# Start-up and tail rescheduling of the trunk kernel: split gain load, softmax step order in the vector engine, earlier conversions, final norm shared by two engines

A Trainium2 kernel in raw Bass, reviewed for correctness before it was run.

## The reference

~~~python
import jax, jax.numpy as jnp
from jax import lax
import numpy as np
D_MODEL = 2048
BATCH = 1
SEQ = 256
DEPTH = 2
N_MIXERS = 2
HEAD_DIM = 128
N_ATTN_HEADS = 12
ATTN_WIDTH = N_ATTN_HEADS * HEAD_DIM
Q_LORA = 512
KV_LORA = 256
IDX_HEADS = 16
IDX_DIM = 64
TOPK_MAX = 256
Q_BLOCK = 128
POOL_WINDOWS = (2, 4, 8, 16)
N_POOL_GROUPS = len(POOL_WINDOWS)
POOL_WIDTH = 1536
POOL_GROUP = POOL_WIDTH // N_POOL_GROUPS
N_MEM = 256
N_MEM_HEADS = 4
MEM_WIDTH = N_MEM_HEADS * HEAD_DIM
MIX_WIDTH = ATTN_WIDTH + MEM_WIDTH
D_FF = -(-8 * D_MODEL // (3 * 256)) * 256
ATTN_SPLITS = (Q_LORA, KV_LORA, IDX_DIM, IDX_HEADS, MEM_WIDTH)
ATTN_IN = sum(ATTN_SPLITS)
POOL_IN = POOL_WIDTH + MEM_WIDTH
N_ATTN_LAYERS = (DEPTH + 1) // 2
N_POOL_LAYERS = DEPTH // 2
EPS = 1e-6
kernel_name = "dsa_pool_hybrid_trunk"
def rmsnorm(x, g):
    xf = x.astype(jnp.float32)
    y = xf * lax.rsqrt(jnp.mean(xf * xf, axis=-1, keepdims=True) + EPS)
    return (y * g.astype(jnp.float32)).astype(x.dtype)
def layernorm(x, g, b):
    xf = x.astype(jnp.float32)
    mu = jnp.mean(xf, axis=-1, keepdims=True)
    var = jnp.mean(jnp.square(xf - mu), axis=-1, keepdims=True)
    y = (xf - mu) * lax.rsqrt(var + EPS)
    return (y * g.astype(jnp.float32) + b.astype(jnp.float32)).astype(x.dtype)
def split_cols(a, sizes):
    offs = np.cumsum(sizes)[:-1].tolist()
    return jnp.split(a, offs, axis=-1)
def dsa_mixer(h, w_in, q_norm, kv_norm, w_uq, w_uk, w_uv, w_idx_uq, idx_k_norm, idx_k_bias):
    B, T, _ = h.shape
    c_q, c_kv, k_idx, w_idx, q_mem = split_cols(h @ w_in, ATTN_SPLITS)
    c_q = rmsnorm(c_q, q_norm)
    c_kv = rmsnorm(c_kv, kv_norm)
    k_idx = layernorm(k_idx, idx_k_norm, idx_k_bias)
    q = (c_q @ w_uq).reshape(B, T, N_ATTN_HEADS, HEAD_DIM)
    q_abs = jnp.einsum('bthd,hcd->bthc', q, w_uk)
    q_idx = (c_q @ w_idx_uq).reshape(B, T, IDX_HEADS, IDX_DIM)
    w_idx = w_idx * (IDX_HEADS ** -0.5 * IDX_DIM ** -0.5)
    k_top = min(TOPK_MAX, T // 4)
    n_blk = T // Q_BLOCK
    key_pos = jnp.arange(T)
    scale = HEAD_DIM ** -0.5
    def block(i):
        t0 = i * Q_BLOCK
        qi = lax.dynamic_slice_in_dim(q_idx, t0, Q_BLOCK, 1)
        wi = lax.dynamic_slice_in_dim(w_idx, t0, Q_BLOCK, 1)
        qa = lax.dynamic_slice_in_dim(q_abs, t0, Q_BLOCK, 1)
        qpos = t0 + jnp.arange(Q_BLOCK)
        s = jax.nn.relu(jnp.einsum('bqhd,bsd->bqhs', qi, k_idx))
        score = jnp.einsum('bqh,bqhs->bqs', wi, s).astype(jnp.float32)
        causal = key_pos[None, :] <= qpos[:, None]
        score = jnp.where(causal[None], score, -jnp.inf)
        _, sel = lax.top_k(score, k_top)
        valid = sel <= qpos[None, :, None]
        c_sel = jax.vmap(lambda c, ix: c[ix])(c_kv, sel)
        logits = jnp.einsum('bqhc,bqkc->bqhk', qa, c_sel).astype(jnp.float32) * scale
        logits = jnp.where(valid[:, :, None, :], logits, -jnp.inf)
        p = jax.nn.softmax(logits, axis=-1).astype(c_sel.dtype)
        return jnp.einsum('bqhk,bqkc->bqhc', p, c_sel)
    o_lat = lax.map(block, jnp.arange(n_blk))
    o_lat = o_lat.transpose(1, 0, 2, 3, 4).reshape(B, T, N_ATTN_HEADS, KV_LORA)
    o = jnp.einsum('bthc,hcd->bthd', o_lat, w_uv).reshape(B, T, ATTN_WIDTH)
    return o, q_mem
def pool_mixer(h, w_in, w_group, scale):
    B, T, _ = h.shape
    proj = h @ w_in
    u, q_mem = proj[..., :POOL_WIDTH], proj[..., POOL_WIDTH:]
    uf = u.astype(jnp.float32)
    cs = jnp.concatenate([jnp.zeros((B, 1, POOL_WIDTH), jnp.float32), jnp.cumsum(uf, axis=1)], axis=1)
    pos = jnp.arange(T)
    outs = []
    for g, w in enumerate(POOL_WINDOWS):
        sl = slice(g * POOL_GROUP, (g + 1) * POOL_GROUP)
        seg = cs[..., sl]
        start = jnp.maximum(pos + 1 - w, 0)
        total = jnp.take(seg, pos + 1, axis=1) - jnp.take(seg, start, axis=1)
        cnt = (pos + 1 - start).astype(jnp.float32)
        outs.append(total / cnt[None, :, None] - uf[..., sl])
    y = jnp.stack(outs, axis=2).astype(u.dtype)
    y = jnp.einsum('btgc,gcd->btgd', y, w_group).reshape(B, T, POOL_WIDTH) * scale
    return y, q_mem
def mem_attend(q_mem, mem_k, mem_v):
    B, T = q_mem.shape[:2]
    logits = jnp.einsum('bthd,bnhd->bhtn', q_mem, mem_k).astype(jnp.float32) * HEAD_DIM ** -0.5
    p = jax.nn.softmax(logits, axis=-1).astype(mem_v.dtype)
    return jnp.einsum('bhtn,bnhd->bthd', p, mem_v).reshape(B, T, MEM_WIDTH)
def setup_inputs(seed: int = 0) -> dict:
    key = jax.random.key(seed)
    ks = iter(jax.random.split(key, 32))
    def nrm(shape, fan_in):
        return jax.random.normal(next(ks), shape, jnp.float32) * fan_in ** -0.5
    def gain(shape):
        return 1.0 + 0.1 * jax.random.normal(next(ks), shape, jnp.float32)
    return {
        "x": jax.random.normal(next(ks), (BATCH, SEQ, D_MODEL), jnp.float32),
        "mem": jax.random.normal(next(ks), (BATCH, N_MEM, D_MODEL), jnp.float32),
        "mixer_norm": gain((DEPTH, D_MODEL)),
        "ffn_norm": gain((DEPTH, D_MODEL)),
        "final_norm": gain((D_MODEL,)),
        "mem_norm": gain((D_MODEL,)),
        "w_mem_kv": nrm((DEPTH, D_MODEL, 2 * MEM_WIDTH), D_MODEL),
        "w_out": nrm((DEPTH, MIX_WIDTH, D_MODEL), MIX_WIDTH),
        "w_gate": nrm((DEPTH, D_MODEL, D_FF), D_MODEL),
        "w_up": nrm((DEPTH, D_MODEL, D_FF), D_MODEL),
        "w_down": nrm((DEPTH, D_FF, D_MODEL), D_FF),
        "w_in_attn": nrm((N_ATTN_LAYERS, D_MODEL, ATTN_IN), D_MODEL),
        "q_norm": gain((N_ATTN_LAYERS, Q_LORA)),
        "kv_norm": gain((N_ATTN_LAYERS, KV_LORA)),
        "w_uq": nrm((N_ATTN_LAYERS, Q_LORA, ATTN_WIDTH), Q_LORA),
        "w_uk": nrm((N_ATTN_LAYERS, N_ATTN_HEADS, KV_LORA, HEAD_DIM), HEAD_DIM),
        "w_uv": nrm((N_ATTN_LAYERS, N_ATTN_HEADS, KV_LORA, HEAD_DIM), KV_LORA),
        "w_idx_uq": nrm((N_ATTN_LAYERS, Q_LORA, IDX_HEADS * IDX_DIM), Q_LORA),
        "idx_k_norm": gain((N_ATTN_LAYERS, IDX_DIM)),
        "idx_k_bias": 0.02 * jax.random.normal(next(ks), (N_ATTN_LAYERS, IDX_DIM), jnp.float32),
        "w_in_pool": nrm((N_POOL_LAYERS, D_MODEL, POOL_IN), D_MODEL),
        "w_pool_group": nrm((N_POOL_LAYERS, N_POOL_GROUPS, POOL_GROUP, POOL_GROUP), POOL_GROUP),
        "pool_scale": gain((N_POOL_LAYERS, POOL_WIDTH)),
    }
def reference(x, mem, mixer_norm, ffn_norm, final_norm, mem_norm, w_mem_kv, w_out, w_gate, w_up, w_down,
              w_in_attn, q_norm, kv_norm, w_uq, w_uk, w_uv, w_idx_uq, idx_k_norm, idx_k_bias,
              w_in_pool, w_pool_group, pool_scale):
    B, T, _ = x.shape
    mem_n = rmsnorm(mem, mem_norm)
    for i in range(DEPTH):
        h = rmsnorm(x, mixer_norm[i])
        j = i // N_MIXERS
        if i % N_MIXERS == 0:
            y, q_mem = dsa_mixer(h, w_in_attn[j], q_norm[j], kv_norm[j], w_uq[j], w_uk[j], w_uv[j],
                                 w_idx_uq[j], idx_k_norm[j], idx_k_bias[j])
        else:
            y, q_mem = pool_mixer(h, w_in_pool[j], w_pool_group[j], pool_scale[j])
        kv = mem_n @ w_mem_kv[i]
        mk = kv[..., :MEM_WIDTH].reshape(B, N_MEM, N_MEM_HEADS, HEAD_DIM)
        mv = kv[..., MEM_WIDTH:].reshape(B, N_MEM, N_MEM_HEADS, HEAD_DIM)
        m = mem_attend(q_mem.reshape(B, T, N_MEM_HEADS, HEAD_DIM), mk, mv)
        x = x + jnp.concatenate([y, m], axis=-1) @ w_out[i]
        h = rmsnorm(x, ffn_norm[i])
        x = x + (jax.nn.silu(h @ w_gate[i]) * (h @ w_up[i])) @ w_down[i]
    return rmsnorm(x, final_norm)
_drawn_inputs = setup_inputs
def setup_inputs(seed=0):
    import zlib
    import numpy as np
    out = dict(_drawn_inputs(seed))
    spreads = {}
    factors = {'mem_norm': 5.353, 'idx_k_bias': 3.301}
    for name, (base, spread) in spreads.items():
        noise = np.random.default_rng([zlib.crc32(name.encode()), seed]).standard_normal(out[name].shape)
        drawn = base * np.exp(spread * noise) if base else spread * noise
        out[name] = __import__('jax').numpy.asarray(drawn.astype(out[name].dtype))
    for name, factor in factors.items():
        out[name] = (out[name] * factor).astype(out[name].dtype)
    return out
~~~

## The kernel before

This version passed the check below.

Parts that the change does not touch are left out, as marked.

~~~python
from contextlib import ExitStack
import concourse.bass as bass
from concourse import mybir
F32 = mybir.dt.float32
F32R = mybir.dt.float32r
ACT = mybir.ActivationFunctionType
ALU = mybir.AluOpType
AX = mybir.AxisListType
P = 128
NW = 512
RING = 4
AHEAD = 3
NBANK = 4
EPS = 1e-6
LAG_P, LAG_O = 2, 3
SLOTS = LAG_P + 1
MASKED = -1.0e30
NONCAUSAL = -1.0e38
TAKEN = -3.0e38
TAKEN_BELOW = -2.0e38
def trunk(nc, x, mem, mixer_norm, ffn_norm, final_norm, mem_norm, w_mem_kv, w_out, w_gate, w_up, w_down,
          w_in_attn, q_norm, kv_norm, w_uq, w_uk, w_uv, w_idx_uq, idx_k_norm, idx_k_bias,
          w_in_pool, w_pool_group, pool_scale, out):
    _, T, D = x.shape
    TT = T // P
    KD = D // P
    DFF = w_gate.shape[2]
    KF = DFF // P
    LAYERS = w_out.shape[0]
    NH, KVL, HD = w_uk.shape[1:]
    QL = q_norm.shape[1]
    KQ, KC = QL // P, KVL // P
    ID = idx_k_norm.shape[1]
    IH = w_idx_uq.shape[2] // ID
    MW = w_mem_kv.shape[2] // 2
    MH = MW // HD
    PW = pool_scale.shape[1]
    NG, PG = w_pool_group.shape[1], w_pool_group.shape[2]
    KG = PG // P
    TOPK = min(256, T // 4)
    ATTN_IN = w_in_attn.shape[2]
    C_KV, C_KI, C_WI, C_QM = QL, QL + KVL, QL + KVL + ID, QL + KVL + ID + IH
    SCALE = HD ** -0.5
    assert TT == 2 and HD == P and MW == NW and QL == NW and 2 * ID == P and T == 2 * P and LAYERS == 2
    assert C_QM + MW == ATTN_IN
    FFN_IT = DFF // NW
    CT_D, CT_F, CT_Q = KD // 2, KF // 2, KQ // 2
    KPC = NW // P
    TILE, CHUNK = {}, {}
    LAST = []
# ... lines 51 to 58 left out
    TILES = tiles
    X_CHUNKS = {"out0": 0, "down0": 4, "out1": 8, "down1": 12}
    HEADS = {"mem0": [(False, h) for h in range(MH)], "self0": [(True, h) for h in range(NH)],
             "mem1": [(False, h) for h in range(MH)]}
    HEADS_BEFORE = {"mem0": 0, "self0": MH, "mem1": MH + NH}
    JOB, TR = {}, {}
# ... lines 65 to 81 left out
    MEM_STEPS = MH + LAG_O
# ... lines 83 to 110 left out
    def kt_of(is_self, h):
        return h if is_self else NH + h
    def spans(is_self):
        return ((0, P), (P, P + T)) if is_self else ((0, T), (T, 2 * T))
    SPAN = P + T
    IN1_ORDER = [3, 0, 1, 2]
    with ExitStack() as ctx:
        def sb(name, shape, dt=F32):
            return ctx.enter_context(nc.sbuf_tensor(name, shape, dt))
        def sem(name):
            return ctx.enter_context(nc.semaphore(name))
        xres = sb("xres", [P, TT, D])
        raw = sb("raw", [P, RING, 2, NW])
        whi = sb("whi", [P, RING, 2, NW], F32R)
        wlo = sb("wlo", [P, RING, 2, NW], F32R)
        stage = sb("stage", [P, TT, NW])
        mk1T = sb("mk1T", [P, MH, T])
        mv1 = sb("mv1", [P, TT, MW])
        ident = sb("ident", [P, P])
        GROWS = dict(mix=0, ffn=LAYERS * KD, mem=2 * LAYERS * KD, q=(2 * LAYERS + 1) * KD)
        GROWS["kv"] = GROWS["q"] + KQ
        GROWS["pool"] = GROWS["kv"] + KC
        GROWS["ki"] = GROWS["pool"] + PW // P
        GROWS["kb"] = GROWS["ki"] + 1
        NGR = GROWS["kb"] + 1
        assert NGR <= P
        grow = sb("grow", [NGR, P])
        gain = sb("gain", [P, NGR])
        ssq = sb("ssq", [P, 9, TT, 4])
        rstd = sb("rstd", [P, 9, TT])
        gsc = sb("gsc", [P, 4, TT])
        ksum = sb("ksum", [P, TT])
        kmean = sb("kmean", [P, TT])
        widx = sb("widx", [P, TT, IH])
        max8 = sb("max8", [P, TT, 8])
        lmax = sb("lmax", [P, SLOTS, TT])
        lsum = sb("lsum", [P, SLOTS, TT])
        linv = sb("linv", [P, SLOTS, TT])
        def gcol(name, k):
            return gain[:, GROWS[name] + k:GROWS[name] + k + 1]
        def place(off, name, shape, dt=F32):
            with ExitStack() as s:
                if off:
                    s.enter_context(nc.sbuf_tensor(f"pad_{name}", [P, off // 4], F32))
                return s.enter_context(nc.sbuf_tensor(name, shape, dt))
        KB = 1024
        H = 0
# ... lines 158 to 164 left out
        M = H + 32 * KB
# ... lines 166 to 197 left out
        psum = ctx.enter_context(nc.psum_tensor("psum", [P, 4 + NBANK, NW], F32))
# ... lines 199 to 203 left out
        taken = [sem("takenA"), sem("takenB")]
        job_done = sem("job_done")
        emptied = [sem(f"emptied{b}") for b in range(NBANK)]
        tr_hi = sem("tr_hi")
        mem_in = [sem(f"mem_in{q}") for q in range(4)]
        x_in = sem("x_in")
        gains_in = sem("gains_in")
        gains_T = sem("gains_T")
        gains_ready = sem("gains_ready")
        ukv_in = sem("ukv_in")
        wg_in = sem("wg_in")
        gfin_in = sem("gfin_in")
        ident_ready = sem("ident_ready")
        ssq_ready = sem("ssq_ready")
# ... lines 218 to 227 left out
        lg_ready = sem("lg_ready")
        exp_done = sem("exp_done")
        p_ready = sem("p_ready")
        counts_ready = sem("counts_ready")
        rcnt_ready = sem("rcnt_ready")
        bands_ready = sem("bands_ready")
        out_piece = sem("out_piece")
        out_done = sem("out_done")
        MEM, X0, CQ, CKV, KIDX, F0, X1, F1, FIN = range(9)
        FFN_NORM = (F0, F1)
        GAIN_LOADS = 10
        def fp(ap):
            return ap.bitcast(F32)
        def wait_chunk(eng, c):
            eng.wait_ge(tile_used, LAST[c] + 1)
        def wait_taken(eng, c):
            eng.wait_ge(taken[c % 2], c // 2 + 1)
# ... lines 245 to 260 left out
        LG = {"mem0": lg_mem, "self0": lg, "mem1": lg}
        PT = {"mem0": pT_mem, "self0": stage, "mem1": stage}
        block = ctx.enter_context(nc.Block())
        @block.sync
        def _(sp):
            memv = mem.rearrange("b (t p) d -> p (b t) d", p=P)
            for q in range(4):
                sp.dma_start(memt[:, :, q * NW:(q + 1) * NW], memv[:, :, q * NW:(q + 1) * NW]).then_inc(mem_in[q], 16)
            def load(w, k, cols, t, more=0):
                if t >= RING:
                    sp.wait_ge(lo_ready, more + (t - RING + 1))
                src = w.rearrange("(k p) n -> p k n", p=P)[:, 2 * k:2 * k + 2, cols]
                sp.dma_start(raw[:, t % RING, :, 0:src.shape[2]], src).then_inc(raw_in[t % RING], 16)
            def product(name, w, per, starts):
                for n, c0 in enumerate(starts):
# ... lines 276 to 283 left out
            for k in range(2 * CT_D):
                if k == RING:
                    sp.dma_start(xres[:, :, :], x.rearrange("b (t p) d -> p (b t) d", p=P)).then_inc(x_in, 16)
                load(w_mem_kv[0], k % CT_D, slice(k // CT_D * NW, (k // CT_D + 1) * NW), TILE["mem0"] + k)
            product("mem1", w_mem_kv[1], CT_D, (0, NW))
# ... lines 289 to 291 left out
            for layer in range(LAYERS):
                if layer:
                    product("in1", w_in_pool[0], CT_D, [n * NW for n in IN1_ORDER])
                product_loop(f"out{layer}", w_out[layer], CT_D)
                with sp.Fori(0, FFN_IT) as i:
                    for half, w in ((0, w_gate), (1, w_up)):
                        for k in range(CT_D):
                            load(w[layer], k, bass.ds(i * NW, NW), TILE[f"ffn{layer}"] + half * CT_D + k, i * (2 * CT_D))
                product_loop(f"down{layer}", w_down[layer], CT_F)
            sp.wait_ge(tile_used, TILE["down1"])
            sp.dma_start(gfin[:, :], final_norm.partition_broadcast(P)).then_inc(gfin_in, 16)
            outv = out.rearrange("b (t p) d -> p (b t) d", p=P)
            for piece in range(2 * TT):
                sp.wait_ge(out_piece, piece + 1)
                tt, c0 = piece // 2, piece % 2 * (D // 2)
                sp.dma_start(outv[:, tt, c0:c0 + D // 2], xres[:, tt, c0:c0 + D // 2]).then_inc(out_done, 16)
            sp.wait_ge(out_done, 16 * 2 * TT)
        @block.gpsimd
        def _(pool):
            seq = [0]
            def step(ins):
                seq[0] += 1
# ... lines 314 to 319 left out
            def rstd_of(n, width, parts):
# ... lines 321 to 329 left out
                step(pool.tensor_scalar(sq, sq, -0.5, 1.5, ALU.mult, ALU.add))
                pool.tensor_tensor(rstd[:, n, :], est, sq, ALU.mult).then_inc(rstd_ready, 1)
                pool.wait_ge(rstd_ready, n + 1)
            pool.wait_ge(ssq_ready, MEM + 1)
            rstd_of(MEM, D, 4)
# ... lines 335 to 341 left out
            rstd_of(KIDX, ID, 1)
            pool.wait_ge(tile_used, TILE["idx"])
            for ct in range(KC):
                pool.dma_start(uk[:, ct, :, :], w_uk[0, :, ct * P:(ct + 1) * P, :].rearrange("h c d -> c h d")).then_inc(ukv_in, 16)
                pool.dma_start(uv[:, ct, :, :], w_uv[0, :, ct * P:(ct + 1) * P, :].rearrange("h c d -> c h d")).then_inc(ukv_in, 16)
            pool.wait_ge(scored, TT * IH)
            for qb, (a, b) in enumerate(spans(True)):
                pool.affine_select(out=work[:, a:b], in_=acc[:, a:b], compare_op=ALU.is_ge, fill=NONCAUSAL,
                                   base=qb * P, pattern=[[-1, b - a]], channel_multiplier=1).then_inc(causal, 1)
            for qb, (a, b) in enumerate(spans(True)):
                pool.wait_ge(mask_raw, qb + 1)
                pool.affine_select(out=maskb[:, a:b], in_=maskb[:, a:b], compare_op=ALU.is_ge, fill=MASKED,
                                   base=qb * P, pattern=[[-1, b - a]], channel_multiplier=1).then_inc(causal, 1)
            wait_taken(pool, CHUNK["out0"] + 3)
            rstd_of(F0, D, 4)
            pool.wait_ge(tile_used, TILE["in1"])
            for g in range(NG):
                pool.dma_start(wg[:, g, :, :], w_pool_group[0, g].rearrange("(k p) d -> p k d", p=P)).then_inc(wg_in, 16)
# ... lines 360 to 362 left out
            step(pool.iota(counts, pattern=[[1, T]], base=1, channel_multiplier=0))
            pool.tensor_copy(rcnt[:, :], counts).then_inc(counts_ready, 1)
            pool.wait_ge(rcnt_ready, 1)
            for g in range(NG):
                win = 2 ** (g + 1)
                step(pool.tensor_scalar(bandA[:, g, :], rcnt[:, :], 1.0 / win, None, ALU.max))
                step(pool.memset(bandC[:, g, :], 1.0 / win))
                for band, width in ((bandA, T), (bandC, P)):
                    step(pool.affine_select(out=band[:, g, :], in_=band[:, g, :], compare_op=ALU.is_ge, fill=0.0,
                                            base=0, pattern=[[1, width]], channel_multiplier=-1))
                    step(pool.affine_select(out=band[:, g, :], in_=band[:, g, :], compare_op=ALU.is_ge, fill=0.0,
                                            base=win - 1, pattern=[[-1, width]], channel_multiplier=1))
                    pool.tensor_tensor(band[:, g, 0:P], band[:, g, 0:P], ident[:, :], ALU.subtract).then_inc(bands_ready, 1)
            wait_taken(pool, CHUNK["out1"] + 3)
            rstd_of(F1, D, 4)
            wait_taken(pool, CHUNK["down1"] + 3)
            rstd_of(FIN, D, 4)
        @block.scalar
        def _(act):
            def convert(t, more=0):
                s, w = t % RING, tile_width(t)
                act.wait_ge(raw_in[s], more * (16 // RING) + 16 * (t // RING + 1))
                if t >= RING:
                    act.wait_ge(tile_used, more + (t - RING + 1))
                act.activation(whi[:, s, :, 0:w], raw[:, s, :, 0:w], ACT.Copy).then_inc(hi_ready, 1)
            nxt = [0]
            def convert_until(end):
                while nxt[0] < min(end, TILES):
                    convert(nxt[0])
                    nxt[0] += 1
            def convert_for(c, n):
                convert_until(first(c) + n + AHEAD)
            def hi_of(name, n, dst, scale):
                wait_job(act, name, n)
                act.activation(dst, bank_of(name, n)[:, 0:T], ACT.Copy, scale=scale).then_inc(tr_hi, 1)
            def squares(src, junk, norm, part):
                for tt in range(TT):
                    ins = act.activation(junk(tt), src(tt), ACT.Square, accum_out=ssq[:, norm, tt, part])
                return ins
            def take(c, dst, c0, norm=None):
                w = chunk_width(c)
                wait_chunk(act, c)
                if norm is not None:
                    act.wait_ge(rstd_ready, norm + 1)
                for tt in range(TT):
                    ins = act.activation(dst[:, tt, c0:c0 + w], psum[:, 2 * (c % 2) + tt, 0:w], ACT.Copy,
                                         scale=1.0 if norm is None else rstd[:, norm, tt:tt + 1])
                ins.then_inc(taken[c % 2], 1)
            def pair(c, tt, a, b):
                return psum[:, 2 * (c % 2) + tt, a:b]
            rows = lambda ap: ap.rearrange("(k p) -> k p", p=P)
            for name, src, number in (("mem", rows(mem_norm), KD), ("mix", mixer_norm.rearrange("l (k p) -> (l k) p", p=P), LAYERS * KD),
                                      ("ffn", ffn_norm.rearrange("l (k p) -> (l k) p", p=P), LAYERS * KD),
                                      ("q", rows(q_norm[0]), KQ), ("kv", rows(kv_norm[0]), KC),
                                      ("pool", rows(pool_scale[0]), PW // P)):
                act.dma_start(grow[GROWS[name]:GROWS[name] + number, :], src).then_inc(gains_in, 16)
            for name, src in (("ki", idx_k_norm), ("kb", idx_k_bias)):
                for h in range(2):
                    act.dma_start(grow[GROWS[name]:GROWS[name] + 1, h * ID:(h + 1) * ID], src).then_inc(gains_in, 16)
            act.wait_ge(gains_ready, 1)
            for k in range(KD):
                if k % KPC == 0:
                    convert_until(AHEAD + k // KPC)
                hi_of("memT", k, mix_hi[:, k, :], gcol("mem", k))
            for q in range(4):
                ins = squares(lambda tt: memt[:, tt, q * NW:(q + 1) * NW], lambda tt: memt[:, tt, q * NW:(q + 1) * NW], MEM, slice(q, q + 1))
            ins.then_inc(ssq_ready, 1)
            c = CHUNK["mem0"]
            convert_until(LAST[c] + 1 + AHEAD)
            take(c, stage, 0, MEM)
            act.wait_ge(x_in, 16)
            act.wait_ge(ssq_ready, MEM + 1)
            for q in range(4):
                ins = squares(lambda tt: xres[:, tt, q * NW:(q + 1) * NW], lambda tt: memt[:, tt, q * NW:(q + 1) * NW], X0, slice(q, q + 1))
            ins.then_inc(ssq_ready, 1)
            def first_input(k0):
                for k in range(k0, k0 + KPC):
                    hi_of("h0", k, h_hi[:, k, :], gcol("mix", k))
            convert_for(c + 1, 6)
            first_input(0)
            convert_until(LAST[c + 1] + 1 + AHEAD)
            take(c + 1, mv0, 0, MEM)
            c = CHUNK["mem1"]
# ... lines 446 to 458 left out
            wait_chunk(act, c)
            act.wait_ge(rstd_ready, X0 + 1)
            wait_job(act, "mk1", MH - 1)
            for tt in range(TT):
# ... lines 463 to 487 left out
            act.activation(kidxT[:, :], bank_of("kidx")[:, 0:T], ACT.Identity, scale=gcol("ki", 0),
                           bias=gcol("kb", 0)).then_inc(emptied_by("kidx"), 1)
            convert_until(LAST[c] + 1 + AHEAD)
            take(c, proj, C_QM, X0)
            def attend(group, s):
                order, lg, pT = HEADS[group], LG[group], PT[group]
                if s < len(order):
                    slot = s % SLOTS
                    act.wait_ge(lg_ready, HEADS_BEFORE[group] + s + 1)
                    for qb, (a, b) in enumerate(spans(order[s][0])):
                        ins = act.activation(lg[:, slot, a:b], lg[:, slot, a:b], ACT.Exp, bias=lmax[:, slot, qb:qb + 1],
                                             accum_out=lsum[:, slot, qb:qb + 1])
                    ins.then_inc(exp_done, 1)
                if 0 <= s - LAG_P < len(order):
                    n = s - LAG_P
# ... lines 503 to 506 left out
                    act.activation(pT[:, n % 2, 0:width], bank_of(f"probs_{group}", n)[:, 0:width],
                                   ACT.Copy).then_inc(emptied_by(f"probs_{group}", n), 1)
                if 0 <= s - LAG_O:
                    n = s - LAG_O
# ... lines 511 to 539 left out
            for j in range(TT * NH // 4):
                wait_job(act, "v", j)
                st, hc = j % TT, j // TT
                act.activation(v[:, st, hc * NW:(hc + 1) * NW], bank_of("v", j), ACT.Copy).then_inc(emptied_by("v", j), 1)
            for hp in range(NH // 2):
                wait_job(act, "k", hp)
                act.activation(kT[:, 2 * hp:2 * hp + 2, :], bank_of("k", hp).rearrange("p (h s) -> p h s", h=2),
                               ACT.Copy).then_inc(emptied_by("k", hp), 1)
            for s in range(NH):
                attend("self0", s)
            def residual(name, per, norm, next_input=None):
                c0 = CHUNK[name]
                for n in range(D // NW):
# ... lines 553 to 557 left out
                    squares(lambda tt: xres[:, tt, n * NW:(n + 1) * NW], lambda tt: pair(c0 + n, tt, 0, NW), norm,
                            slice(n, n + 1)).then_inc(taken[n % 2], 1)
            def ffn(layer):
                t0, c0, job0, norm = TILE[f"ffn{layer}"], CHUNK[f"ffn{layer}"], JOB[f"hid{layer}", 0], FFN_NORM[layer]
                def silu(more):
                    act.wait_ge(tile_used, more + (LAST[c0] + 1))
                    act.wait_ge(rstd_ready, norm + 1)
                    for tt in range(TT):
                        ins = act.activation(stage[:, tt, :], pair(c0, tt, 0, NW), ACT.Silu, scale=rstd[:, norm, tt:tt + 1])
                    ins.then_inc(taken[0], 1)
                def hidden(kt):
                    for k in range(KPC):
                        j = job0 + k
                        act.wait_ge(job_done, kt + (j + 1))
                        act.activation(hid_hi[:, bass.ds(kt + k, 1), :].rearrange("p a t -> p (a t)"),
                                       bank[j % NBANK][:, 0:T], ACT.Copy).then_inc(tr_hi, 1)
                with act.Fori(0, FFN_IT) as i:
                    for k in range(CT_D):
# ... lines 576 to 606 left out
            for g in (2, 3):
                convert_for(c + 4, g)
                group(g)
            residual("out1", CT_D, F1, ("f1", "ffn", KD))
            ffn(1)
            residual("down1", CT_F, FIN)
        @block.vector
        def _(dve):
            seq = [0]
            def did(ins):
                seq[0] += 1
                ins.then_inc(dve_seq, 1)
                return seq[0]
            def convert(t, more=0):
# ... lines 621 to 623 left out
            nxt = [0]
            def convert_until(end):
                while nxt[0] < min(end, TILES):
                    convert(nxt[0])
                    nxt[0] += 1
            def convert_for(c, n):
                convert_until(first(c) + n + AHEAD)
            def lo_of(name, n, dst, hi, scale):
                dve.wait_ge(tr_hi, TR[name, n] + 1)
                dve.scalar_tensor_tensor(out=dst, in0=bank_of(name, n)[:, 0:T], scalar=scale, in1=fp(hi), op0=ALU.mult,
                                         op1=ALU.subtract).then_inc(emptied_by(name, n), 1)
            def copy_of(name, n, dst):
                wait_job(dve, name, n)
                dve.tensor_copy(dst, bank_of(name, n)[:, 0:T]).then_inc(emptied_by(name, n), 1)
            dve.wait_ge(gains_T, 1)
            dve.tensor_copy(gain[:, :], psum[:, 3, 0:NGR]).then_inc(gains_ready, 1)
            dve.wait_ge(gains_ready, 1)
            for k in range(KD):
                if k % KPC == 0:
                    convert_until(AHEAD + k // KPC)
                lo_of("memT", k, mix_lo[:, k, :], mix_hi[:, k, :], gcol("mem", k))
            def first_input(k0):
                for k in range(k0, k0 + KPC):
                    lo_of("h0", k, h_lo[:, k, :], h_hi[:, k, :], gcol("mix", k))
            def mem_keys(l, dst):
                convert_for(CHUNK[f"mem{l}"] + 1, 4)
                for h in range(MH):
# ... lines 651 to 665 left out
            wait_taken(dve, c)
            dve.wait_ge(rstd_ready, CQ + 1)
            for tt in range(TT):
                dve.tensor_scalar(proj[:, tt, 0:QL], proj[:, tt, 0:QL], rstd[:, CQ, tt:tt + 1], None, ALU.mult).then_inc(cq_normed, 1)
            c += 1
            convert_for(c, 6)
# ... lines 672 to 674 left out
            wait_taken(dve, c)
            dve.wait_ge(dve_seq, did(dve.tensor_scalar(kmean[:, :], ksum[:, :], -1.0 / ID, None, ALU.mult)))
            for tt in range(TT):
                dve.tensor_scalar(kdup[:, tt, 0, :], proj[:, tt, C_KI:C_WI], kmean[:, tt:tt + 1], None, ALU.add).then_inc(kidx_centred, 1)
            dve.tensor_scalar(widx[:, :, :], proj[:, :, C_WI:C_QM], IH ** -0.5 * ID ** -0.5, None, ALU.mult)
            convert_until(LAST[c] + 1 + 4)
            dve.wait_ge(rstd_ready, CKV + 1)
            for tt in range(TT):
                dve.tensor_scalar(proj[:, tt, C_KV:C_KI], proj[:, tt, C_KV:C_KI], rstd[:, CKV, tt:tt + 1], None, ALU.mult).then_inc(kv_normed, 1)
            c += 1
            convert_for(c, 3)
            dve.wait_ge(rstd_ready, KIDX + 1)
            for tt in range(TT):
                dve.tensor_scalar(kdup[:, tt, 1, :], kdup[:, tt, 0, :], rstd[:, KIDX, tt:tt + 1], None, ALU.mult).then_inc(kv_normed, 1)
                dve.tensor_scalar(kdup[:, tt, 0, :], kdup[:, tt, 0, :], rstd[:, KIDX, tt:tt + 1], None, ALU.mult).then_inc(kv_normed, 1)
            convert_for(c, 5)
            for k in range(KC):
                wait_job(dve, "ckv", k)
                dve.tensor_scalar(ckvT[:, k, :], bank_of("ckv", k)[:, 0:T], gcol("kv", k), None, ALU.mult).then_inc(emptied_by("ckv", k), 1)
            def attend(group, s):
                order, lg = HEADS[group], LG[group]
                if 0 <= s - 1 < len(order):
                    slot = (s - 1) % SLOTS
                    dve.wait_ge(exp_done, HEADS_BEFORE[group] + s)
                    dve.wait_ge(dve_seq, did(dve.reciprocal(linv[:, slot, :], lsum[:, slot, :])))
                    for qb, (a, b) in enumerate(spans(order[s - 1][0])):
                        ins = dve.tensor_scalar(lg[:, slot, a:b], lg[:, slot, a:b], linv[:, slot, qb:qb + 1], None, ALU.mult)
                    ins.then_inc(p_ready, 1)
                if s < len(order):
                    is_self, h = order[s]
                    slot, both = s % SLOTS, spans(is_self)
                    width = both[-1][1]
                    if is_self and h == 0:
                        dve.wait_ge(causal, 2 * TT)
                    wait_job(dve, f"logits_{group}", s)
                    if s >= SLOTS:
                        wait_job(dve, f"probs_{group}", s - SLOTS)
                    src, dst = bank_of(f"logits_{group}", s)[:, 0:width], lg[:, slot, 0:width]
                    if is_self:
                        ins = dve.scalar_tensor_tensor(out=dst, in0=src, scalar=SCALE, in1=maskb[:, :], op0=ALU.mult, op1=ALU.add)
                    else:
                        ins = dve.tensor_scalar(dst, src, SCALE, None, ALU.mult)
                    ins.then_inc(emptied_by(f"logits_{group}", s), 1)
                    wait_emptied(dve, f"logits_{group}", s)
                    for qb, (a, b) in enumerate(both):
                        ins = dve.tensor_reduce(out=lmax[:, slot, qb:qb + 1], in_=lg[:, slot, a:b], axis=AX.X, op=ALU.max, negate=True)
                    ins.then_inc(lg_ready, 1)
                if 0 <= s - LAG_O:
                    n = s - LAG_O
                    kt = kt_of(*order[n])
                    lo_of(f"output_{group}", n, mix_lo[:, kt, :], mix_hi[:, kt, :], 1.0)
            c = CHUNK["idx"]
            convert_until(LAST[c] + 1 + AHEAD)
            for h in range(MH):
# ... lines 729 to 747 left out
            for h in range(IH):
                wait_emptied(dve, "score", h)
                for qb, (a, b) in enumerate(spans(True)):
                    w = widx[:, qb, h:h + 1]
                    if h == 0:
                        dve.tensor_scalar(acc[:, a:b], relus[:, 0, a:b], w, None, ALU.mult).then_inc(scored, 1)
                    else:
                        dve.wait_ge(scored, TT * (h - 1) + qb + 1)
                        dve.scalar_tensor_tensor(out=acc[:, a:b], in0=relus[:, h % 2, a:b], scalar=w, in1=acc[:, a:b],
                                                 op0=ALU.mult, op1=ALU.add).then_inc(scored, 1)
            for n in range(2):
                for k in range(KPC):
                    copy_of(f"q{n + 1}", k, qT[:, (n + 1) * KPC + k, :])
            written = [None, None]
            for r in range(TOPK // 8):
                best = []
                for qb, (a, b) in enumerate(spans(True)):
                    if r == 0:
                        dve.wait_ge(causal, qb + 1)
                    else:
                        dve.wait_ge(dve_seq, written[qb])
                    best.append(did(dve.max(out=max8[:, qb, :], in_=work[:, a:b])))
                for qb, (a, b) in enumerate(spans(True)):
                    dve.wait_ge(dve_seq, best[qb])
                    written[qb] = did(dve.match_replace(out=work[:, a:b], in_to_replace=max8[:, qb, :], in_values=work[:, a:b],
                                                        imm_value=TAKEN))
            for qb, (a, b) in enumerate(spans(True)):
                dve.wait_ge(dve_seq, written[qb])
                dve.tensor_scalar(maskb[:, a:b], work[:, a:b], TAKEN_BELOW, MASKED, ALU.is_gt, ALU.mult).then_inc(mask_raw, 1)
            for s in range(NH):
                attend("self0", s)
            def residual(name, next_input=None):
                c0 = CHUNK[name]
                for n in range(D // NW):
                    convert_until(LAST[c0 + n] + 1 + AHEAD)
                    wait_chunk(dve, c0 + n)
                    cols = xres[:, :, n * NW:(n + 1) * NW]
                    dve.tensor_tensor(cols, cols, psum[:, 2 * (n % 2):2 * (n % 2) + 2, :], ALU.add).then_inc(x_new, 1)
                    if next_input:
                        for k in range(KPC * n, KPC * (n + 1)):
                            lo_of(next_input[0], k, h_lo[:, k, :], h_hi[:, k, :], gcol(next_input[1], next_input[2] + k))
            def ffn(layer):
                t0, c0, job0, norm = TILE[f"ffn{layer}"], CHUNK[f"ffn{layer}"], JOB[f"hid{layer}", 0], FFN_NORM[layer]
                tr0 = TR[f"hid{layer}", 0]
                flat = lambda h, kt: h[:, bass.ds(kt, 1), :].rearrange("p a t -> p (a t)")
                with dve.Fori(0, FFN_IT) as i:
                    for k in range(2 * CT_D):
                        convert(t0 + AHEAD + k, i * (2 * CT_D))
                    dve.wait_ge(tile_used, i * (2 * CT_D) + (LAST[c0 + 1] + 1))
                    dve.wait_ge(taken[0], i + (c0 // 2 + 1))
                    dve.wait_ge(rstd_ready, norm + 1)
                    for tt in range(TT):
                        ins = dve.scalar_tensor_tensor(out=stage[:, tt, :], in0=psum[:, 2 + tt, :], scalar=rstd[:, norm, tt:tt + 1],
# ... lines 801 to 809 left out
            for n in range(LAG_O):
                convert_for(c, n + 1)
                attend("self0", NH + n)
            residual("out0", ("f0", "ffn", 0))
            ffn(0)
            residual("down0", ("h1", "mix", KD))
            dve.wait_ge(counts_ready, 1)
            dve.reciprocal(rcnt[:, :], rcnt[:, :]).then_inc(rcnt_ready, 1)
            c = CHUNK["in1"]
            def group(g):
                for n in range(g * KG, (g + 1) * KG):
                    lo_of("group", n, mix_lo[:, n, :], mix_hi[:, n, :], gcol("pool", n))
            convert_for(c + 1, 3)
            for h in range(MH):
                copy_of("qmem1", h, qmemT[:, h, :])
            for s in range(MEM_STEPS):
                convert_for(c + 2, s + 1)
                attend("mem1", s)
            convert_for(c + 3, 2)
            for k in range(2 * KPC):
                copy_of("pool", k, yT[:, k, :])
            convert_for(c + 3, 5)
# ... lines 832 to 837 left out
            for g in (2, 3):
                convert_for(c + 4, g)
                group(g)
            residual("out1", ("f1", "ffn", KD))
            ffn(1)
            residual("down1")
            dve.wait_ge(rstd_ready, FIN + 1)
            dve.wait_ge(gfin_in, 16)
            for piece in range(2 * TT):
                tt, c0 = piece // 2, piece % 2 * (D // 2)
                cols = xres[:, tt, c0:c0 + D // 2]
                dve.scalar_tensor_tensor(out=cols, in0=cols, scalar=rstd[:, FIN, tt:tt + 1], in1=gfin[:, c0:c0 + D // 2],
                                         op0=ALU.mult, op1=ALU.mult).then_inc(out_piece, 1)
        @block.tensor
        def _(pe):
            def products(t, n, hi, lo, p, tiles_in_chunk, more=0):
                w = tile_width(t)
                pe.wait_ge(lo_ready, more + (t + 1))
                for k in (2 * n, 2 * n + 1):
                    for tt in range(TT):
                        for a, b in ((hi, whi), (hi, wlo), (lo, whi)):
                            ins = pe.matmul(psum[:, 2 * p + tt, 0:w], a[:, k, tt * P:(tt + 1) * P], b[:, t % RING, k % 2, 0:w],
                                            start=(k == 0 and a is hi and b is whi),
                                            stop=(k == 2 * tiles_in_chunk - 1 and a is lo))
                ins.then_inc(tile_used, 1)
            def chunk(c, hi, lo, before={}, needs={}):
                per = LAST[c] - first(c) + 1
# ... lines 865 to 872 left out
            def bank_for(name, n=0):
# ... lines 874 to 876 left out
                return bank[j % NBANK]
            def transposes(name, src, k0, number, n0=0):
                for n in range(number):
                    b = bank_for(name, n0 + n)
# ... lines 881 to 884 left out
                return {n: [(name, 2 * n), (name, 2 * n + 1)] for n in tiles}
            def memory(k0):
                def run():
                    pe.wait_ge(mem_in[k0 // KPC], 16)
                    transposes("memT", memt, k0, KPC, k0)
                    if k0 == 0:
                        pe.wait_ge(gains_in, 16 * GAIN_LOADS)
                        pe.transpose(psum[:, 3, 0:NGR], grow[:, :], ident[0:NGR, 0:NGR]).then_inc(gains_T, 1)
                return run
            pe.wait_ge(ident_ready, 1)
            c = CHUNK["mem0"]
            chunk(c, mix_hi, mix_lo, {0: memory(0), 1: memory(4), 3: memory(8), 5: memory(12)}, k_jobs("memT", range(CT_D)))
            pe.wait_ge(gains_ready, 1)
            def mem_keys(l):
                def run():
                    wait_taken(pe, CHUNK[f"mem{l}"])
                    transposes(f"mk{l}", stage, 0, MH)
                return run
            def first_input(k0):
                def run():
                    pe.wait_ge(x_in, 16)
# ... lines 906 to 922 left out
            def attend(group, s):
# ... lines 924 to 939 left out
                if 0 <= s - LAG_P < len(order):
                    n = s - LAG_P
                    b = bank_for(f"probs_{group}", n)
                    pe.wait_ge(p_ready, HEADS_BEFORE[group] + n + 1)
                    at = 0
                    for st in range(TT):
# ... lines 946 to 1017 left out
            def hidden_of(layer, i):
                c0, job0 = CHUNK[f"ffn{layer}"], JOB[f"hid{layer}", 0]
                pe.wait_ge(taken[1], i + (c0 // 2 + 1))
                for k in range(KPC):
                    j = job0 + k
# ... lines 1023 to 1025 left out
                    ins.then_inc(job_done, 1)
            def ffn(layer):
                t0, c0, name = TILE[f"ffn{layer}"], CHUNK[f"ffn{layer}"], f"f{layer}"
                chunk(c0, h_hi, h_lo, {1: new_input(name, X_CHUNKS[f"out{layer}"], 3)}, k_jobs(name, range(CT_D)))
                chunk(c0 + 1, h_hi, h_lo)
                with pe.Fori(1, FFN_IT) as i:
                    for half in range(2):
                        pe.wait_ge(taken[half], i + (c0 // 2))
                        for n in range(CT_D):
                            if half == 0 and n == 1:
# ... lines 1036 to 1050 left out
            down_product(0, "h1")
            def pooled(k0, number, u_chunk):
                def run():
                    wait_taken(pe, u_chunk)
# ... lines 1055 to 1086 left out
INPUTS = ["x", "mem", "mixer_norm", "ffn_norm", "final_norm", "mem_norm", "w_mem_kv", "w_out", "w_gate", "w_up", "w_down",
          "w_in_attn", "q_norm", "kv_norm", "w_uq", "w_uk", "w_uv", "w_idx_uq", "idx_k_norm", "idx_k_bias",
          "w_in_pool", "w_pool_group", "pool_scale"]
def kernel(**inputs):
# ... lines 1091 to 1095 left out
    for name in INPUTS:
        a = np.ascontiguousarray(inputs[name])
        arrays[f"in_{name}"] = a
        args.append(nc.dram_tensor(f"in_{name}", a.shape, mybir.dt.from_np(a.dtype), kind="ExternalInput").ap())
    y = nc.dram_tensor("y", arrays["in_x"].shape, F32, kind="ExternalOutput").ap()
# ... lines 1101 to 1104 left out
~~~

## The change

The change shortens the kernel's head and tail. The memory-norm gains get their own small load and transpose, so memory transposes need not wait for the other nine gain loads, and ScalarE converts weight tiles between its sum-of-squares passes. In attention, VectorE handles the next head's logits before normalising the previous head. The final gain is multiplied into the residual while the last product is still running, and the closing scale by `rstd` is split by token tile between ScalarE and VectorE, with one output semaphore for each.

~~~diff
--- before.py
+++ after.py
@@ -126,17 +126,19 @@
         stage = sb("stage", [P, TT, NW])
         mk1T = sb("mk1T", [P, MH, T])
         mv1 = sb("mv1", [P, TT, MW])
         ident = sb("ident", [P, P])
-        GROWS = dict(mix=0, ffn=LAYERS * KD, mem=2 * LAYERS * KD, q=(2 * LAYERS + 1) * KD)
+        GROWS = dict(mix=0, ffn=LAYERS * KD, q=2 * LAYERS * KD)
         GROWS["kv"] = GROWS["q"] + KQ
         GROWS["pool"] = GROWS["kv"] + KC
         GROWS["ki"] = GROWS["pool"] + PW // P
         GROWS["kb"] = GROWS["ki"] + 1
         NGR = GROWS["kb"] + 1
         assert NGR <= P
         grow = sb("grow", [NGR, P])
         gain = sb("gain", [P, NGR])
+        grow_mem = sb("grow_mem", [KD, P])
+        gain_mem = sb("gain_mem", [P, KD])
         ssq = sb("ssq", [P, 9, TT, 4])
         rstd = sb("rstd", [P, 9, TT])
         gsc = sb("gsc", [P, 4, TT])
         ksum = sb("ksum", [P, TT])
@@ -206,8 +208,9 @@
         emptied = [sem(f"emptied{b}") for b in range(NBANK)]
         tr_hi = sem("tr_hi")
         mem_in = [sem(f"mem_in{q}") for q in range(4)]
         x_in = sem("x_in")
+        gain_mem_in = sem("gain_mem_in")
         gains_in = sem("gains_in")
         gains_T = sem("gains_T")
         gains_ready = sem("gains_ready")
         ukv_in = sem("ukv_in")
@@ -230,13 +233,14 @@
         p_ready = sem("p_ready")
         counts_ready = sem("counts_ready")
         rcnt_ready = sem("rcnt_ready")
         bands_ready = sem("bands_ready")
-        out_piece = sem("out_piece")
+        x_gained = sem("x_gained")
+        out_piece = [sem("out_piece0"), sem("out_piece1")]
         out_done = sem("out_done")
         MEM, X0, CQ, CKV, KIDX, F0, X1, F1, FIN = range(9)
         FFN_NORM = (F0, F1)
-        GAIN_LOADS = 10
+        GAIN_LOADS = 9
         def fp(ap):
             return ap.bitcast(F32)
         def wait_chunk(eng, c):
             eng.wait_ge(tile_used, LAST[c] + 1)
@@ -297,15 +301,14 @@
                     for half, w in ((0, w_gate), (1, w_up)):
                         for k in range(CT_D):
                             load(w[layer], k, bass.ds(i * NW, NW), TILE[f"ffn{layer}"] + half * CT_D + k, i * (2 * CT_D))
                 product_loop(f"down{layer}", w_down[layer], CT_F)
-            sp.wait_ge(tile_used, TILE["down1"])
-            sp.dma_start(gfin[:, :], final_norm.partition_broadcast(P)).then_inc(gfin_in, 16)
             outv = out.rearrange("b (t p) d -> p (b t) d", p=P)
-            for piece in range(2 * TT):
-                sp.wait_ge(out_piece, piece + 1)
-                tt, c0 = piece // 2, piece % 2 * (D // 2)
-                sp.dma_start(outv[:, tt, c0:c0 + D // 2], xres[:, tt, c0:c0 + D // 2]).then_inc(out_done, 16)
+            for n in range(2):
+                for tt in (1, 0):
+                    sp.wait_ge(out_piece[tt], n + 1)
+                    sp.dma_start(outv[:, tt, n * (D // 2):(n + 1) * (D // 2)],
+                                 xres[:, tt, n * (D // 2):(n + 1) * (D // 2)]).then_inc(out_done, 16)
             sp.wait_ge(out_done, 16 * 2 * TT)
         @block.gpsimd
         def _(pool):
             seq = [0]
@@ -374,8 +377,10 @@
                                             base=win - 1, pattern=[[-1, width]], channel_multiplier=1))
                     pool.tensor_tensor(band[:, g, 0:P], band[:, g, 0:P], ident[:, :], ALU.subtract).then_inc(bands_ready, 1)
             wait_taken(pool, CHUNK["out1"] + 3)
             rstd_of(F1, D, 4)
+            pool.wait_ge(tile_used, TILE["down1"])
+            pool.dma_start(gfin[:, :], final_norm.partition_broadcast(P)).then_inc(gfin_in, 16)
             wait_taken(pool, CHUNK["down1"] + 3)
             rstd_of(FIN, D, 4)
         @block.scalar
         def _(act):
@@ -410,9 +415,10 @@
                 ins.then_inc(taken[c % 2], 1)
             def pair(c, tt, a, b):
                 return psum[:, 2 * (c % 2) + tt, a:b]
             rows = lambda ap: ap.rearrange("(k p) -> k p", p=P)
-            for name, src, number in (("mem", rows(mem_norm), KD), ("mix", mixer_norm.rearrange("l (k p) -> (l k) p", p=P), LAYERS * KD),
+            act.dma_start(grow_mem[:, :], rows(mem_norm)).then_inc(gain_mem_in, 16)
+            for name, src, number in (("mix", mixer_norm.rearrange("l (k p) -> (l k) p", p=P), LAYERS * KD),
                                       ("ffn", ffn_norm.rearrange("l (k p) -> (l k) p", p=P), LAYERS * KD),
                                       ("q", rows(q_norm[0]), KQ), ("kv", rows(kv_norm[0]), KC),
                                       ("pool", rows(pool_scale[0]), PW // P)):
                 act.dma_start(grow[GROWS[name]:GROWS[name] + number, :], src).then_inc(gains_in, 16)
@@ -422,20 +428,23 @@
             act.wait_ge(gains_ready, 1)
             for k in range(KD):
                 if k % KPC == 0:
                     convert_until(AHEAD + k // KPC)
-                hi_of("memT", k, mix_hi[:, k, :], gcol("mem", k))
+                hi_of("memT", k, mix_hi[:, k, :], gain_mem[:, k:k + 1])
             for q in range(4):
+                convert_until(2 * AHEAD + 1 + q)
                 ins = squares(lambda tt: memt[:, tt, q * NW:(q + 1) * NW], lambda tt: memt[:, tt, q * NW:(q + 1) * NW], MEM, slice(q, q + 1))
             ins.then_inc(ssq_ready, 1)
             c = CHUNK["mem0"]
             convert_until(LAST[c] + 1 + AHEAD)
             take(c, stage, 0, MEM)
             act.wait_ge(x_in, 16)
             act.wait_ge(ssq_ready, MEM + 1)
             for q in range(4):
+                convert_for(c + 1, q + 1)
                 ins = squares(lambda tt: xres[:, tt, q * NW:(q + 1) * NW], lambda tt: memt[:, tt, q * NW:(q + 1) * NW], X0, slice(q, q + 1))
             ins.then_inc(ssq_ready, 1)
+            act.wait_ge(gains_ready, 2)
             def first_input(k0):
                 for k in range(k0, k0 + KPC):
                     hi_of("h0", k, h_hi[:, k, :], gcol("mix", k))
             convert_for(c + 1, 6)
@@ -609,8 +618,13 @@
                 group(g)
             residual("out1", CT_D, F1, ("f1", "ffn", KD))
             ffn(1)
             residual("down1", CT_F, FIN)
+            act.wait_ge(x_gained, 4)
+            act.wait_ge(rstd_ready, FIN + 1)
+            for n in range(2):
+                cols = xres[:, 0, n * (D // 2):(n + 1) * (D // 2)]
+                act.activation(cols, cols, ACT.Copy, scale=rstd[:, FIN, 0:1]).then_inc(out_piece[0], 1)
         @block.vector
         def _(dve):
             seq = [0]
             def did(ins):
@@ -635,14 +649,17 @@
             def copy_of(name, n, dst):
                 wait_job(dve, name, n)
                 dve.tensor_copy(dst, bank_of(name, n)[:, 0:T]).then_inc(emptied_by(name, n), 1)
             dve.wait_ge(gains_T, 1)
-            dve.tensor_copy(gain[:, :], psum[:, 3, 0:NGR]).then_inc(gains_ready, 1)
+            dve.tensor_copy(gain_mem[:, :], psum[:, 3, 0:KD]).then_inc(gains_ready, 1)
             dve.wait_ge(gains_ready, 1)
             for k in range(KD):
                 if k % KPC == 0:
                     convert_until(AHEAD + k // KPC)
-                lo_of("memT", k, mix_lo[:, k, :], mix_hi[:, k, :], gcol("mem", k))
+                lo_of("memT", k, mix_lo[:, k, :], mix_hi[:, k, :], gain_mem[:, k:k + 1])
+            dve.wait_ge(gains_T, 2)
+            dve.tensor_copy(gain[:, :], psum[:, 3, 0:NGR]).then_inc(gains_ready, 1)
+            dve.wait_ge(gains_ready, 2)
             def first_input(k0):
                 for k in range(k0, k0 + KPC):
                     lo_of("h0", k, h_lo[:, k, :], h_hi[:, k, :], gcol("mix", k))
             def mem_keys(l, dst):
@@ -692,15 +709,8 @@
                 wait_job(dve, "ckv", k)
                 dve.tensor_scalar(ckvT[:, k, :], bank_of("ckv", k)[:, 0:T], gcol("kv", k), None, ALU.mult).then_inc(emptied_by("ckv", k), 1)
             def attend(group, s):
                 order, lg = HEADS[group], LG[group]
-                if 0 <= s - 1 < len(order):
-                    slot = (s - 1) % SLOTS
-                    dve.wait_ge(exp_done, HEADS_BEFORE[group] + s)
-                    dve.wait_ge(dve_seq, did(dve.reciprocal(linv[:, slot, :], lsum[:, slot, :])))
-                    for qb, (a, b) in enumerate(spans(order[s - 1][0])):
-                        ins = dve.tensor_scalar(lg[:, slot, a:b], lg[:, slot, a:b], linv[:, slot, qb:qb + 1], None, ALU.mult)
-                    ins.then_inc(p_ready, 1)
                 if s < len(order):
                     is_self, h = order[s]
                     slot, both = s % SLOTS, spans(is_self)
                     width = both[-1][1]
@@ -718,8 +728,15 @@
                     wait_emptied(dve, f"logits_{group}", s)
                     for qb, (a, b) in enumerate(both):
                         ins = dve.tensor_reduce(out=lmax[:, slot, qb:qb + 1], in_=lg[:, slot, a:b], axis=AX.X, op=ALU.max, negate=True)
                     ins.then_inc(lg_ready, 1)
+                if 0 <= s - 1 < len(order):
+                    slot = (s - 1) % SLOTS
+                    dve.wait_ge(exp_done, HEADS_BEFORE[group] + s)
+                    dve.wait_ge(dve_seq, did(dve.reciprocal(linv[:, slot, :], lsum[:, slot, :])))
+                    for qb, (a, b) in enumerate(spans(order[s - 1][0])):
+                        ins = dve.tensor_scalar(lg[:, slot, a:b], lg[:, slot, a:b], linv[:, slot, qb:qb + 1], None, ALU.mult)
+                    ins.then_inc(p_ready, 1)
                 if 0 <= s - LAG_O:
                     n = s - LAG_O
                     kt = kt_of(*order[n])
                     lo_of(f"output_{group}", n, mix_lo[:, kt, :], mix_hi[:, kt, :], 1.0)
@@ -775,15 +792,24 @@
                 dve.wait_ge(dve_seq, written[qb])
                 dve.tensor_scalar(maskb[:, a:b], work[:, a:b], TAKEN_BELOW, MASKED, ALU.is_gt, ALU.mult).then_inc(mask_raw, 1)
             for s in range(NH):
                 attend("self0", s)
+            def final_gain(n):
+                wait_taken(dve, CHUNK["down1"] + n)
+                dve.wait_ge(gfin_in, 16)
+                for tt in range(TT):
+                    cols = xres[:, tt, n * NW:(n + 1) * NW]
+                    ins = dve.tensor_tensor(cols, cols, gfin[:, n * NW:(n + 1) * NW], ALU.mult)
+                ins.then_inc(x_gained, 1)
             def residual(name, next_input=None):
                 c0 = CHUNK[name]
                 for n in range(D // NW):
                     convert_until(LAST[c0 + n] + 1 + AHEAD)
                     wait_chunk(dve, c0 + n)
                     cols = xres[:, :, n * NW:(n + 1) * NW]
                     dve.tensor_tensor(cols, cols, psum[:, 2 * (n % 2):2 * (n % 2) + 2, :], ALU.add).then_inc(x_new, 1)
+                    if not next_input and n:
+                        final_gain(n - 1)
                     if next_input:
                         for k in range(KPC * n, KPC * (n + 1)):
                             lo_of(next_input[0], k, h_lo[:, k, :], h_hi[:, k, :], gcol(next_input[1], next_input[2] + k))
             def ffn(layer):
@@ -812,17 +838,17 @@
                 attend("self0", NH + n)
             residual("out0", ("f0", "ffn", 0))
             ffn(0)
             residual("down0", ("h1", "mix", KD))
-            dve.wait_ge(counts_ready, 1)
-            dve.reciprocal(rcnt[:, :], rcnt[:, :]).then_inc(rcnt_ready, 1)
             c = CHUNK["in1"]
             def group(g):
                 for n in range(g * KG, (g + 1) * KG):
                     lo_of("group", n, mix_lo[:, n, :], mix_hi[:, n, :], gcol("pool", n))
             convert_for(c + 1, 3)
             for h in range(MH):
                 copy_of("qmem1", h, qmemT[:, h, :])
+            dve.wait_ge(counts_ready, 1)
+            dve.reciprocal(rcnt[:, :], rcnt[:, :]).then_inc(rcnt_ready, 1)
             for s in range(MEM_STEPS):
                 convert_for(c + 2, s + 1)
                 attend("mem1", s)
             convert_for(c + 3, 2)
@@ -840,15 +866,14 @@
                 group(g)
             residual("out1", ("f1", "ffn", KD))
             ffn(1)
             residual("down1")
+            final_gain(3)
             dve.wait_ge(rstd_ready, FIN + 1)
-            dve.wait_ge(gfin_in, 16)
-            for piece in range(2 * TT):
-                tt, c0 = piece // 2, piece % 2 * (D // 2)
-                cols = xres[:, tt, c0:c0 + D // 2]
-                dve.scalar_tensor_tensor(out=cols, in0=cols, scalar=rstd[:, FIN, tt:tt + 1], in1=gfin[:, c0:c0 + D // 2],
-                                         op0=ALU.mult, op1=ALU.mult).then_inc(out_piece, 1)
+            dve.wait_ge(x_gained, 4)
+            for n in range(2):
+                cols = xres[:, 1, n * (D // 2):(n + 1) * (D // 2)]
+                dve.tensor_scalar(cols, cols, rstd[:, FIN, 1:2], None, ALU.mult).then_inc(out_piece[1], 1)
         @block.tensor
         def _(pe):
             def products(t, n, hi, lo, p, tiles_in_chunk, more=0):
                 w = tile_width(t)
@@ -887,15 +912,19 @@
                 def run():
                     pe.wait_ge(mem_in[k0 // KPC], 16)
                     transposes("memT", memt, k0, KPC, k0)
                     if k0 == 0:
+                        pe.wait_ge(gain_mem_in, 16)
+                        pe.transpose(psum[:, 3, 0:KD], grow_mem[:, :], ident[0:KD, 0:KD]).then_inc(gains_T, 1)
+                    if k0 == KD - KPC:
                         pe.wait_ge(gains_in, 16 * GAIN_LOADS)
+                        pe.wait_ge(gains_ready, 1)
                         pe.transpose(psum[:, 3, 0:NGR], grow[:, :], ident[0:NGR, 0:NGR]).then_inc(gains_T, 1)
                 return run
             pe.wait_ge(ident_ready, 1)
             c = CHUNK["mem0"]
             chunk(c, mix_hi, mix_lo, {0: memory(0), 1: memory(4), 3: memory(8), 5: memory(12)}, k_jobs("memT", range(CT_D)))
-            pe.wait_ge(gains_ready, 1)
+            pe.wait_ge(gains_ready, 2)
             def mem_keys(l):
                 def run():
                     wait_taken(pe, CHUNK[f"mem{l}"])
                     transposes(f"mk{l}", stage, 0, MH)
~~~

## The check

The check is the build for the chip, then a run in the instruction-level simulator with its race detector on. The run must end, and the outputs must be finite and agree with the reference within bounds. The ways it can end:

A. it passes
B. a data race: two accesses to the same memory (SBUF, PSUM or DRAM) that nothing orders, a PSUM bank conflict among them
C. a semaphore race: a wait that different increments can meet, or an increment or clear that is not ordered with a wait and can change what the wait sees
D. deadlock or hang: instructions wait on each other for ever, whether the build finds the cycle, the simulator stops, or the run times out
E. NaN or inf turns up in an output or on the way
F. wrong values: finite, but they differ from the reference by more than the check allows
G. a read of memory that was never written or still holds another tile's data, or an access out of bounds
H. the build refuses the kernel: no space, an operand or instruction that the hardware rules do not allow, or a check of the builder such as low-precision accumulation
I. the chip stops the program with an error

## The review, before the run

**Gain split.** Bank 3 is written twice by PE and read twice by VectorE.
- The second transpose sits behind `pe.wait_ge(gains_ready, 1)`, so it cannot overwrite what the first `tensor_copy` is reading.
- Chunk 1 (banks 2 and 3) starts after `pe.wait_ge(gains_ready, 2)`.
- Loads: mix, ffn, q, kv, pool give 5, and ki, kb twice each give 4. That is 9 = `GAIN_LOADS`.
- Rows: mix 0, ffn 32, q 64, kv 68, pool 70, ki 82, kb 83, so NGR = 84.
- ScalarE and VectorE both wait for `gains_ready` 2 before their first visible `gcol`.

**Deadlock at the second gain wait.** VectorE stops at `dve.wait_ge(gains_T, 2)` with tiles 0 to 5 converted. PE issues that transpose in `memory(12)`, before tile 5. Tiles 0 to 4 need `lo_ready` 5 and memT jobs up to 9, all done by then. It is safe.

**Earlier conversions on ScalarE.**
- `convert_until(2 * AHEAD + 1 + q)` reaches tile 9. That needs `tile_used` 6 (tile 5) and a raw load that waited for `lo_ready` 6. Both are available without the MEM statistics.
- `convert_for(c + 1, q + 1)` reaches tile 14 and needs `tile_used` 11, the third tile of chunk 1. `take(c, stage, 0, MEM)` comes earlier, so PE is not waiting for a later ScalarE instruction.

**Attention reorder.** At step s VectorE now does logits s, then normalises s-1, then output s-3.
- `SLOTS` is 3, so slots s and s-1 differ. Slot s is freed by `wait_job(dve, f"probs_{group}", s - SLOTS)`.
- PE makes probs s-3 in step s-1. It needs `p_ready` from VectorE step s-2, which is already issued.
- Logits s comes before PE's probs s-2 in the same PE step, so no cycle appears.
- `lmax`, `lsum` and `linv` keep their chain through `lg_ready`, `exp_done` and `p_ready`. The reciprocal still waits on its own `dve_seq`.

**Reciprocal of counts.** It now follows the qmem1 copies. Those need `rstd` X1, which must be produced before the counts wait, because `rstd_ready` counts in order and F1 comes after the bands. Bands serve the later pool jobs, so there is no cycle.

**Final norm.**
- `final_gain(n)` overwrites columns whose squares ScalarE must have read. `wait_taken(dve, CHUNK["down1"] + n)` orders that. The same chain (`x_new`, ScalarE, `taken`) orders VectorE's add before its own multiply.
- Calls are n = 0, 1, 2 inside `residual` and 3 after it, so `x_gained` reaches 4. Only `residual("down1")` has no `next_input`.
- VectorE at step n has passed `wait_chunk(c0 + n)`. That chunk's conversions follow ScalarE's squares for n-1, so the `taken` wait cannot lock.
- ScalarE scales tile 0 and VectorE tile 1, both after `x_gained` 4 and `rstd_ready` FIN+1. Each `out_piece` semaphore has one producer and two increments. The sync engine waits for 1 and then 2 on each, and `out_done` still totals 64.
- The squares use the ungained residual, and x·g·rstd differs from x·rstd·g only by fp32 rounding.

**Least trusted: `gfin`.** Its DMA moved to the Pool queue and can now start at the beginning of down1. The wait is still `tile_used >= TILE["down1"]`, but the ordering that came from SP having issued every down1 load is gone. The placement of `gfin` is not shown.
If it overlays the ffn input `h_hi`/`h_lo`, the wait is enough. Their writers reach PE through `tr_hi` and `emptied`, and the last reads are ffn1's tiles. An overlay on `hid_*` would race, but the old wait points to the former.
VectorE waits for `gfin_in` before reading.

**Space.** `grow_mem` adds 512 B per partition, while `gain_mem` (64 B) replaces 64 B of `gain`. The visible fixed tensors take about 78 KiB of roughly 208 KiB usable (the Trainium skill, "SBUF — State Buffer"). The overlay region is hidden, so a small risk stays.

Chances: A 0.88, B 0.04, C 0.01, D 0.03, E 0.005, F 0.01, G 0.005, H 0.02, I 0.00.
Forecast: A

## The result

The version passed the check.

## Why

The run passed, so the orderings below were enough in the simulator. No trial with a part left out is shown, so each slip named here is not run.

**Bank 3, two gain transposes.** PE writes it twice and VectorE copies it out twice. `pe.wait_ge(gains_ready, 1)` holds the second transpose until the first copy has finished. `pe.wait_ge(gains_ready, 2)` holds later use of the bank until the second copy has finished. By the lines shown the first wait is a second guard: `memory(12)` stands after tiles 0 to 4, whose products wait for `lo_ready`, and VectorE's conversions come after its own wait for `gains_ready` 1. The new count also fits: five loads plus two rows loaded in two halves give 9, which is `GAIN_LOADS`.

**Earlier conversions.** With RING 4, tile t needs `tile_used` of t - 3. The last call in the MEM loop reaches tile 9 and needs 6. The last call in the X0 loop reaches tile 14 and needs 11. Neither needs a result that ScalarE produces after the call.

**Attention order.** With SLOTS = 3, logits s wait for probs s - 3. Their `p_ready` comes from VectorE step s - 2, already issued. With a single slot, logits s would wait for probs s - 1, whose normalisation now stands later in the same step. That would lock.

**Counts.** The reciprocal now follows the qmem1 copies, which presumably depend on the X1 statistics (the lines that scale them are left out). Pool waits for `rcnt_ready` before the bands, so X1 must come before that wait. It does: `rstd_of` ends in `pool.wait_ge(rstd_ready, n + 1)`, so X1 precedes F1. No X1 call stands in the printed lines from `pool.iota(counts` to `rstd_of(F1, D, 4)`.

**Final gain.** `wait_taken(dve, CHUNK["down1"] + n)` keeps the in-place multiply behind ScalarE's squares of the same columns. For n = 0 to 2 the next chunk's conversions, which follow those squares on ScalarE, already stand before VectorE's `wait_chunk`. For n = 3 no such chunk follows, and dropping the wait there would let the squares read gained values, or race. `x_gained` gets one increment from each of n = 0 to 3, which meets the wait for 4. Tile 0 is then scaled by ScalarE alone and tile 1 by VectorE alone. Each `out_piece` semaphore has one producer and two increments.

**The `gfin` load.** VectorE now waits for `gfin_in` at n = 1 of the last residual, inside down1. In the old order, SP would issue that load only after `product_loop("down1", ...)`. The loads in that product wait on `lo_ready` from VectorE. D_FF is 5632, so down1 has 4 × 22 = 88 tiles. At that point VectorE has converted at most 2 × 22 + 3 = 47 of them, so SP would be stuck about four tiles further on and never reach the load. On the Pool queue the load needs only `tile_used` of `TILE["down1"]` and the F1 statistics, so the cycle is absent.

**Numerics.** The squares still use the ungained residual. Multiplying by the gain before `rstd` changes only rounding.

What is not settled is which buffer `gfin` shares memory with. Its placement is left out. The pass shows that the race detector found no conflict, but not which line orders the load against the earlier user.

## On a chip

No chip run is shown. The `gfin` load now goes through GpSimd, and the Trainium skill ("DMA: Bandwidth & Descriptors") says those descriptors are generated by Q7 cores, while "SBUF — State Buffer" says VectorE in a 2-port mode locks GpSimd out meanwhile. By the code, `gfin_in` makes this a question of time rather than of values; whether the tail really gets shorter on a chip is open.

## The review in hindsight

The forecast was right. What decided it was counting each new wait against its producer: `gains_ready` 1 and 2, nine gain loads, the conversion limits of 9 and 14, the probs distance of three slots, and `x_gained` at 4.

The review argued the X1 order from the fact that `rstd_ready` counts in order, which is the right ground with lines left out.

One real gap remains. On `gfin` the review noted the new start time but argued only about memory: "VectorE waits for `gfin_in` before reading." It did not ask whether the DMA's issuer can get that far while VectorE waits inside down1. Reading `final_gain(n - 1)` in `residual` together with the load's new place in the Pool stream closes this, and shows that the load could not keep its old place on the sync queue, after all of down1's loads. The doubt about what memory `gfin` overlays was fair, since its placement is left out, and the weight put on it was small.

## What to carry to other kernels

When a consumer's wait moves earlier, check that the issuing queue can reach the load without needing anything that the consumer produces only after that wait; here the move to the Pool queue avoids a cycle. When steps inside a software pipeline are reordered, recount the distance between a slot's reuse and the step that frees it. When a shared PSUM bank gets a second use, look for a wait on the first reader in front of the second write.
